# A change to a kernel

A Trainium2 kernel in Tile. Each change is traced through the code before it is run; then its result is given, and at the end why.

## The inputs

From the reference program:

~~~python
D_MODEL = 1024
BATCH = 1
SEQ = 256
DEPTH = 2
GRID_W = 64
CTX_LEN = 256
Q_BLOCK = 128
ROPE_THETA = 10000.0
NORM_EPS = 1e-6
N_MOD = 6
GQA_HEADS = 8
GQA_KV_HEADS = 2
GQA_GROUP = GQA_HEADS // GQA_KV_HEADS
GQA_HEAD_DIM = 64
GQA_WIDTH = GQA_HEADS * GQA_HEAD_DIM
LRU_WIDTH = 512
LRU_BLOCKS = 8
LRU_BLOCK_W = LRU_WIDTH // LRU_BLOCKS
CONV_WIDTH = 4
CONV_PAD = (1, 2)
LRU_C = 8.0
MLA_HEADS = 8
MLA_NOPE = 64
MLA_ROPE = 32
MLA_V = 64
MLA_Q_LORA = 384
MLA_KV_LORA = 256
MLA_WIDTH = MLA_HEADS * MLA_V
N_BRANCHES = 3
IN_WIDTHS = (GQA_WIDTH, GQA_KV_HEADS * GQA_HEAD_DIM, GQA_KV_HEADS * GQA_HEAD_DIM, LRU_WIDTH, LRU_WIDTH,
             MLA_Q_LORA, MLA_KV_LORA, MLA_ROPE, N_BRANCHES * D_MODEL)
IN_WIDTH = sum(IN_WIDTHS)
N_EXPERTS = 16
N_GROUPS = 4
EXPERTS_PER_GROUP = N_EXPERTS // N_GROUPS
TOPK_GROUPS = 1
GROUP_SCORE_TOPK = 2
TOP_K = 2
EXPERT_FF = 512
ROUTED_SCALE = 1.0
kernel_name = 'hybrid_gqa_rglru_mla_moe_prefix'
~~~

The reference program's inputs, by name, type and shape:

~~~text
x: float32 [1, 256, 1024]
c: float32 [1, 1024]
ctx: float32 [1, 256, 1024]
c_ctx: float32 [1024]
w_mod: float32 [2, 1024, 6144]
b_mod: float32 [2, 6144]
norm_mix: float32 [2, 1024]
norm_ffn: float32 [2, 1024]
w_in: float32 [2, 1024, 5536]
gqa_q_norm: float32 [2, 64]
gqa_k_norm: float32 [2, 64]
conv_w: float32 [2, 4, 512]
conv_b: float32 [2, 512]
lru_w_a: float32 [2, 2, 8, 64, 64]
lru_b_a: float32 [2, 2, 512]
lru_w_i: float32 [2, 2, 8, 64, 64]
lru_b_i: float32 [2, 2, 512]
lru_lam: float32 [2, 2, 512]
mla_q_a_norm: float32 [2, 384]
mla_w_qb: float32 [2, 384, 768]
mla_kv_a_norm: float32 [2, 256]
mla_w_kvb: float32 [2, 256, 1024]
w_branch_attn: float32 [2, 512, 1024]
w_branch_lru: float32 [2, 512, 1024]
w_branch_mla: float32 [2, 512, 1024]
w_out: float32 [2, 1024, 1024]
router_w: float32 [1024, 16]
router_bias: float32 [16]
moe_w_gate: float32 [2, 16, 1024, 512]
moe_w_up: float32 [2, 16, 1024, 512]
moe_w_down: float32 [2, 16, 512, 1024]
final_norm: float32 [1024]
~~~

## The kernel

This version passes the check below. Parts that the changes do not touch are left out, as marked.

~~~python
# ... lines 1 to 3 stand in the diff
import concourse.tile as tile
from concourse import mybir
from concourse.bass import ds
F32 = mybir.dt.float32
F32R = mybir.dt.float32r
BF = mybir.dt.bfloat16
I32 = mybir.dt.int32
AF = mybir.ActivationFunctionType
OP = mybir.AluOpType
# ... lines 13 to 19 left out
NE = 16
# ... lines 21 to 24 left out
WG = 2048
SPLIT = 512
NS = 2
ND = NE - NS
DCAP = (192,) + (128,) * 4 + (64,) * 9
ROWS = (NS * 128 + sum(DCAP), NE * 64)
# ... lines 31 to 36 stand in the diff
    ("cosg", 128), ("sing", 128), ("cosm", 64), ("sinm", 64),
    ("gqk", 512), ("iota", 128), ("rbias", 16), ("tok", 4), ("rw", 256),
    ("xe", 64), ("xi", 16), ("dcap", 14), ("dbase", 14), ("adj", 16),
]
_OFF, _o = {}, 0
for _n, _w in _FIELDS:
# ... lines 43 to 48 stand in the diff
        e = ctx.enter_context
        self.const = e(tc.tile_pool(name="const", bufs=1))
        self.small = e(tc.tile_pool(name="small", bufs=4))
        self.mp = e(tc.tile_pool(name="modp", bufs=2))
        self.wp = e(tc.tile_pool(name="wp", bufs=4))
        self.sp = e(tc.tile_pool(name="split", bufs=4))
        self.ps = e(tc.tile_pool(name="ps", bufs=1, space=PSUM))
# ... lines 56 to 61 stand in the diff
    def acc(self):
        return self.ps.tile([128, 512], F32, name="acc", bufs=4)
    def at(self):
        return self.ps.tile([128, 512], F32, name="at", bufs=2)
    def tp(self):
        return self.ps.tile([128, 512], F32, name="tp", bufs=2)
    def load(self, src, k):
        n = src.shape[-1]
        w = self.wp.tile([128, WG], F32, name="w")
        self.nc.sync.dma_start(w[:, :n], src)
        return w[:, :n].rearrange("p (k n) -> p k n", k=k)
    def copy(self, out, in_):
        self.flip ^= 1
        if self.flip:
# ... lines 76 to 81 stand in the diff
        nc.tensor.matmul(acc, ah, bl, start=False, stop=False)
        nc.tensor.matmul(acc, al, bh, start=False, stop=stop)
    def rstd(self, ss, n, width):
        nc = self.nc
        v = self.small.tile([128, 8], F32, name="rv")
        r = self.small.tile([128, 8], F32, name="rr")
# ... lines 88 to 90 left out
    def split(self, src):
        nc = self.nc
        m, n = src.shape[1:]
        h = self.sp.tile([128, SPLIT], F32R, name="wh")[:, :m * n].rearrange("p (m n) -> p m n", m=m)
        l = self.sp.tile([128, SPLIT], F32R, name="wl")[:, :m * n].rearrange("p (m n) -> p m n", m=m)
        nc.scalar.copy(h, src)
        nc.vector.tensor_sub(l, src, h.bitcast(F32))
        return h, l
    def proj_pairs(self, parts, lh, ll, evac):
        n = parts[0][0].shape[2]
        kc = sum(h.shape[1] for h, _ in parts)
        for pair in ((0, 1), (2, 3)):
            accs = {t: self.acc() for t in pair}
            kk = 0
            for h, l in parts:
                for k in range(h.shape[1]):
                    for t in pair:
                        a = slice(t * 128, (t + 1) * 128)
                        self.mm3(accs[t][:, :n], lh[:, kk, a], ll[:, kk, a], h[:, k, :], l[:, k, :],
                                 kk == 0, kk == kc - 1)
                    kk += 1
            for t in pair:
                evac(t, accs[t])
# ... lines 114 to 120 stand in the diff
        step = max(1, SPLIT // n)
        kk = 0
        for w in ws:
            for k0 in range(0, w.shape[1], step):
# ... lines 125 to 131 stand in the diff
        for t in tiles:
            evac(t, accs[t])
# ... lines 134 to 140 stand in the diff
            for i in range(4):
                k = k0 + i
                nc.tensor.matmul(a[:, :n], h[:, i, :], hh[:, k, t0:], start=k == 0, stop=False)
                nc.tensor.matmul(a[:, :n], h[:, i, :], hl[:, k, t0:], start=False, stop=False)
                nc.tensor.matmul(a[:, :n], l[:, i, :], hh[:, k, t0:], start=False, stop=k == kc - 1)
        return a[:, :n]
    def setup(self):
        nc, const = self.nc, self.const
        self.cp = const.tile([128, NCONST], F32, name="cp")
        nc.scalar.dma_start(self.cp, self.I["cpack"])
# ... lines 151 to 169 left out
        with self.pool("setup") as T:
# ... lines 171 to 181 left out
            nc.scalar.activation(x, z, AF.Exp, scale=-1.0)
# ... lines 183 to 197 left out
    def mod_group(self, l, g):
        for _ in self.mod_steps(l, g):
            pass
    def mod_steps(self, l, g):
        nc = self.nc
        bias = self.mp.tile([128, 512], F32, name="mb")
        nc.scalar.dma_start(bias, self.I["bmod"][l, g])
        ps = self.acc()
        for k in range(KC):
            w = self.load(self.I["wmod"][l, g, k], 4)
            for j in range(4):
                nc.tensor.matmul(ps[32 * j:32 * j + 32, :], self.cs[:, k, :], w[:, j, :],
                                 start=k == 0, stop=k == KC - 1, tile_position=(0, 32 * j))
            if k < KC - 1:
                yield
        row = self.mp.tile([128, 512], F32, name="mb")
        nc.vector.tensor_add(row, ps, bias)
        if g:
            nc.gpsimd.dma_start(self.modd[l][g - 1], row)
            yield
            return
        tp = self.tp().rearrange("p (q r) -> p q r", q=4)
        for q in range(4):
            nc.tensor.transpose(tp[:, q, :], row[:, q * 128:(q + 1) * 128], self.ident)
        v = tp.rearrange("p q (j r) -> p j q r", r=32)
        A = self.const.tile([128, 2, 8], F32, name=f"modA{l}")
        B = self.const.tile([128, 2, 8], F32, name=f"modB{l}")
        gm = self.c("gmix").rearrange("p (l j q) -> p l j q", l=2, j=2)[:, l]
        for s in range(2):
            Av = A[:, s].rearrange("p (j q) -> p j q", j=2)
# ... lines 228 to 230 left out
        self.modAB[l] = (A, B)
        yield
    def mod_row(self, dst, l, g, j0, s):
        t = self.modd[l][g - 1]
        src = bass.AP(tensor=t.tensor, offset=t.offset + (32 * j0 + s) * 512, ap=[[0, 128], [32 * 512, 2], [1, 512]])
        self.nc.gpsimd.dma_start(dst.rearrange("p (j n) -> p j n", j=2), src)
# ... lines 237 to 242 left out
    def first_h(self, hp):
        nc = self.nc
        self.xT = hp.tile([128, 8, 512], F32, name="xT", bufs=1)
        for t in range(4):
# ... lines 247 to 250 left out
            for k0 in (0, 4):
# ... lines 252 to 255 left out
                self.copy(self.xT[:, k0:k0 + 4, t * 128:(t + 1) * 128], tp.rearrange("p (k q) -> p k q", q=128))
    def first_mod(self, hh, hl):
        nc = self.nc
        A, B = self.modAB[0]
        for k in range(KC):
            f = self.xT[:, k]
            for s in range(2):
                c = slice(s * 256, (s + 1) * 256)
                if s:
                    nc.scalar.activation(f[:, c], f[:, c], AF.Identity, scale=A[:, s, k:k + 1], bias=B[:, s, k:k + 1])
                else:
                    nc.vector.tensor_scalar(f[:, c], f[:, c], A[:, s, k:k + 1], B[:, s, k:k + 1],
                                            op0=OP.mult, op1=OP.add)
            nc.scalar.copy(hh[:, k, :], f)
            nc.vector.tensor_sub(hl[:, k, :], f, hh[:, k, :].bitcast(F32))
    def next_h(self, hp, x, t, l, hh, hl):
        nc = self.nc
        A, B = self.modAB[l]
# ... lines 274 to 278 left out
        for k0 in (0, 4):
# ... lines 280 to 282 left out
            for k in range(k0, k0 + 4):
                c = slice((k - k0) * 128, (k - k0 + 1) * 128)
                if k % 2:
                    nc.scalar.activation(f[:, k], tp[:, c], AF.Identity, scale=A[:, s, k:k + 1], bias=B[:, s, k:k + 1])
                else:
                    nc.vector.tensor_scalar(f[:, k], tp[:, c], A[:, s, k:k + 1], B[:, s, k:k + 1],
                                            op0=OP.mult, op1=OP.add)
        c = slice(t * 128, (t + 1) * 128)
        nc.scalar.copy(hh[:, :, c], f)
        nc.vector.tensor_sub(hl[:, :, c], f, hh[:, :, c].bitcast(F32))
    def zero_extra(self, l):
        zt = self.mp.tile([128, 512], F32, name="mb")
        self.nc.gpsimd.memset(zt, 0.0)
# ... lines 296 to 302 stand in the diff
        q0 = 256 if lat else 0
        for pr, (ha, hb) in enumerate(pairs):
            pts = {h: pool.tile([128, 4, 256], F32, name="pt", bufs=2) for h in (ha, hb)}
            for qi in range(2):
                sc = {}
                for h in (ha, hb):
# ... lines 309 to 314 stand in the diff
                    ri = self.small.tile([128, 1], F32, name="ri")
                    p = pool.tile([128, 512], F32, name="p", bufs=3)
                    nc.vector.tensor_reduce(nm, sc[h][:, :nk], axis=AX.X, op=OP.max, negate=True)
                    nc.scalar.activation(p[:, :nk], sc[h][:, :nk], AF.Exp, bias=nm, accum_out=sm)
                    nc.vector.reciprocal(ri, sm)
                    nc.vector.tensor_scalar(p[:, :nk], p[:, :nk], ri, None, op0=OP.mult)
                    tp = self.tp()
                    for c in range(nkc):
                        nc.tensor.transpose(tp[:, c * 128:(c + 1) * 128], p[:, c * 128:(c + 1) * 128], self.ident)
                    self.copy(pts[h][:, :nkc, qi * 128:(qi + 1) * 128],
                              tp[:, :nk].rearrange("p (c q) -> p c q", q=128))
            o = self.acc()
            for c in range(nkc):
                for i, h in enumerate((ha, hb)):
# ... lines 329 to 335 stand in the diff
        nc = self.nc
        self.qT = G.tile([128, 4, 512], F32, name="qT")
        self.kT = G.tile([128, 2, 512], F32, name="kT")
        self.vg = G.tile([128, 4, 128], F32, name="vg")
        gqk = self.c("gqk").rearrange("p (l f d) -> p l f d", l=2, f=4)[:, l]
        tb = G.tile([128, 2, 2, 2, 64], F32, name="tb")
        gs = G.tile([128, 64], F32, name="gs")
# ... lines 343 to 375 left out
        def put_kv(t, a):
            self.copy(self.vg[:, t, :], a[:, 128:256])
# ... lines 378 to 380 left out
            dst = slice(t * 128, (t + 1) * 128)
            for i in range(2):
                for j in range(2):
                    self.copy(self.kT[j * 64:(j + 1) * 64, i, dst], tp[i * 64:(i + 1) * 64, :128])
        def put_q(t, a):
            qn = norm_rope(a, t, 8, 0)
            tp = self.tp()
            for i in range(4):
                nc.tensor.transpose(tp[:, i * 128:(i + 1) * 128], qn[:, i * 128:(i + 1) * 128], self.ident)
# ... lines 390 to 401 stand in the diff
        for m in range(4):
            if m % 2 == 0:
                w = self.load(self.I["wx"][l, m // 2], 16)
            a = self.proj_ch(w[:, m % 2 * 8:m % 2 * 8 + 8], hh, hl, 0)
            nc.scalar.copy(zxp[:, m, :, 1:257], a.rearrange("p (s t) -> p s t", s=2))
        n = 512 - t0
        for m in range(4):
            if m % 2 == 0:
                w = self.load(self.I["wy"][l, m // 2], 16)
            a = self.proj_ch(w[:, m % 2 * 8:m % 2 * 8 + 8], hh, hl, t0)
            s = T.tile([128, 512], F32, name="sq")
            nc.scalar.activation(s[:, :n], a, AF.Square)
# ... lines 414 to 421 stand in the diff
        nc.scalar.dma_start(lw.rearrange("p a b c d -> p (a b c d)"), self.I["wlru"][l])
        cw = self.c("convw").rearrange("p (l m j) -> p l m j", l=2, m=4)
        cb = self.c("convb").rearrange("p (l m) -> p l m", l=2)
        for m in range(4):
            u = T.tile([128, 512], F32, name="u")
            u2 = u.rearrange("p (s t) -> p s t", s=2)
            nc.vector.tensor_scalar(u2, zxp[:, m, :, 0:256], cw[:, l, m, 0:1], cb[:, l, m:m + 1],
                                    op0=OP.mult, op1=OP.add)
            for j in range(1, 4):
                nc.vector.scalar_tensor_tensor(u2, zxp[:, m, :, j:j + 256], cw[:, l, m, j:j + 1], u2,
# ... lines 432 to 436 left out
            for d in range(2):
                ix = (l * 2 + d) * 4 + m
                for gi, (dst, hb) in enumerate(((tr, self.hba), (ti, self.hbi))):
                    g = self.at()
                    for i in range(2):
                        s = slice(i * 64, (i + 1) * 64)
                        nc.tensor.matmul(g[s, :], lw[s, d, gi, m, :], u[s, :], start=True, stop=True)
                    nc.scalar.activation(dst[:, d, :], g, AF.Tanh, scale=0.5, bias=hb[:, ix:ix + 1])
# ... lines 445 to 450 stand in the diff
            nc.scalar.activation(b, b, AF.Sqrt)
# ... lines 452 to 457 stand in the diff
                y = x[:, d, s]
                return y[:, ::-1] if d else y
            for d in range(2):
# ... lines 461 to 471 stand in the diff
        cos = self.c("cosm").rearrange("p (t d) -> p t d", t=2)[:, t - 2]
        sin = self.c("sinm").rearrange("p (t a b d) -> p t a b d", t=2, a=2, b=2)[:, t - 2]
        v1 = t1[:, :nh].rearrange("p h (a b d) -> p h a b d", a=2, b=2)
        v0 = z.rearrange("p h (a b d) -> p h a b d", a=2, b=2)
        for a in range(2):
# ... lines 477 to 481 left out
    def mla_in(self, l, M, T, hh, hl, tiles):
# ... lines 483 to 490 left out
        def norm(a, n, dst):
# ... lines 492 to 495 left out
            nc.vector.tensor_scalar(dst, a, r[:, 0:1], None, op0=OP.mult)
        def put_ck(t, a):
            nc.scalar.copy(self.kr[:, t, :], a[:, 256:288])
# ... lines 499 to 503 left out
        def flip(src, n, tl, g, dh, dl):
            t0 = tl[0] * 128
            for j in range(n):
                tp = self.tp()
                for t in tl:
                    nc.tensor.transpose(tp[:, t * 128:(t + 1) * 128], src[:, t, j * 128:(j + 1) * 128], self.ident)
                f = T.tile([128, 512], F32, name="mf")
                nc.vector.tensor_scalar(f[:, t0:], tp[:, t0:], g[:, j:j + 1], None, op0=OP.mult)
                nc.scalar.copy(dh[:, j, t0:], f[:, t0:])
# ... lines 513 to 522 stand in the diff
        kms, qms = {}, {}
        def put_k(t, a):
            km = T.tile([128, 4, 96], F32, name="km", bufs=4)
            a3 = a.rearrange("p (h d) -> p h d", d=128)
            self.copy(km[:, :, 0:64], a3[:, :, 0:64])
            nc.gpsimd.tensor_copy(km[:, :, 64:96], self.kr[:, t:t + 1, :].to_broadcast([128, 4, 32]))
            self.copy(vm[:, t], a3[:, :, 64:128])
            kms[t] = km
        def put_q(t, a):
            qm = T.tile([128, 4, 96], F32, name="km", bufs=4)
            nc.scalar.activation(qm.rearrange("p h d -> p (h d)"), a[:, :384], AF.Copy, scale=MLA_SCALE)
            if t >= 2:
                self.rope_m(T, qm[:, :, 64:96], t, 4)
            qms[t] = qm
        def flip(src, dst, tl):
            t0 = min(tl) * 128
            for h in range(4):
                tp = self.tp()
                for t in tl:
# ... lines 542 to 574 stand in the diff
        ws = [[self.load(self.I["wout"][l, n, i], 4) for i in range(2)] for n in range(2)]
        rt = self.routing_tiles(XP, nt)
        nf = self.I["nffn"]
        rw = self.c("rw").rearrange("p (k e) -> p k e", e=32)
        with self.pool("am", side="right") as T:
            G = {}
            def rows(s):
# ... lines 582 to 589 left out
                G[s] = (g1, A2, B2)
            ssq = {}
            def proj(s, n):
                cols = slice(n * 512, (n + 1) * 512)
                def put(t, a):
                    y = T.tile([128, 512], F32, name="ytmp")
                    nc.vector.scalar_tensor_tensor(y, a, 0.5, G[s][0][:, cols], op0=OP.mult, op1=OP.mult)
                    nc.vector.tensor_add(x[t][:, cols], x[t][:, cols], y)
# ... lines 598 to 604 stand in the diff
                lg = T.tile([128, 2, NE], F32, name="lg")
                for i in range(2):
                    t = 2 * s + i
                    ss = self.small.tile([128, 1], F32, name="ss")
                    nc.vector.tensor_add(ss, ssq[t][:, 0:1], ssq[t][:, 1:2])
                    r = self.rstd(ss, 1, D)
                    for n in range(2):
                        cols = slice(n * 512, (n + 1) * 512)
# ... lines 613 to 619 left out
                        nc.scalar.copy(h2T[:, n * 4:n * 4 + 4, i * 128:(i + 1) * 128],
                                       tp.rearrange("p (k q) -> p k q", q=128))
                    nc.gpsimd.dma_start(self.h2d[l][(t - tiles[0]) * 128:(t - tiles[0] + 1) * 128], h2[t])
# ... lines 623 to 634 left out
                self.choose(T, rt, lg, 2 * s - tiles[0])
# ... lines 636 to 665 left out
    def choose(self, T, rt, lg, i0):
        nc = self.nc
        V = nc.vector
        t2 = slice(i0, i0 + 2)
        def tl(name, *shape):
            return T.tile([128, 2] + list(shape), F32, name="c" + name)
        sc = tl("sc", NE)
        sel = tl("sel", NE)
        nc.scalar.activation(sc, lg, AF.Tanh, scale=0.5)
# ... lines 675 to 688 left out
        def first_max(src, n, dst):
# ... lines 690 to 696 left out
            V.tensor_tensor(dst, cd[:, :, :n], mx[:, :, None].to_broadcast([128, 2, n]), op=OP.is_equal)
# ... lines 698 to 702 left out
        o1, o2 = rt["oh1"][:, t2], rt["oh2"][:, t2]
        first_max(sel, NE, o1)
        V.scalar_tensor_tensor(sel, o1, -10.0 * BIG, sel, op0=OP.mult, op1=OP.add)
        first_max(sel, NE, o2)
        V.tensor_add(rt["asg"][:, t2], o1, o2)
        pr, w1, w2, tot = tl("pr", NE), tl("w1", 1), tl("w2", 1), tl("tot", 1)
        V.tensor_mul(pr, o1, sc)
        V.tensor_reduce(w1, pr, axis=AX.X, op=OP.add)
        V.tensor_mul(pr, o2, sc)
        V.tensor_reduce(w2, pr, axis=AX.X, op=OP.add)
# ... lines 713 to 716 left out
    def ranks(self, l, T, rt, i0):
        nc = self.nc
        V = nc.vector
        ps = self.at()
# ... lines 721 to 725 left out
        t2 = slice(i0, i0 + 2)
# ... lines 727 to 730 left out
        pr = T.tile([128, 2, NE], F32, name="spr2")
        V.scalar_tensor_tensor(st, rt["rk"][:, t2], float(NE), self.c("iota")[:, None, :NE].to_broadcast([128, 2, NE]),
                               op0=OP.mult, op1=OP.add)
        for oh, n in (("oh1", "pt1"), ("oh2", "pt2")):
            fl = T.tile([128, 2], F32, name="sfl2")
            V.tensor_mul(pr, st, rt[oh][:, t2])
            V.tensor_reduce(fl, pr, axis=AX.X, op=OP.add)
            V.tensor_copy(rt[n][:, t2], fl)
        for i in (i0, i0 + 1):
            for n in ("pt1", "pt2"):
# ... lines 741 to 744 left out
                rt["sc"].append(q)
    def slots(self, l, T, rt, nt):
# ... lines 747 to 760 left out
        else:
# ... lines 762 to 778 left out
            for dst, src in ((cap, "dcap"), (base, "dbase")):
                V.tensor_mul(cm, pm, self.c(src)[:, None, :].to_broadcast(full))
                V.tensor_reduce(dst[:, NS:], cm, axis=AX.X, op=OP.add)
# ... lines 782 to 791 left out
        on = T.tile([128, nb], F32, name="xon")
# ... lines 793 to 799 left out
        V.tensor_tensor_scan(po1, on, fl1, 0.0, op0=OP.mult, op1=OP.add)
# ... lines 801 to 808 left out
        pr = T.tile([128, nt, NE], F32, name="spr")
# ... lines 810 to 813 left out
        for j in range(XJ):
            V.scalar_tensor_tensor(pr, ra, 128.0 * j, dl[:, j][:, None, :].to_broadcast(full), op0=OP.is_ge, op1=OP.mult)
            V.tensor_add(sy, sy, pr)
        for oh, dst in (("oh1", "py1"), ("oh2", "py2")):
            V.tensor_mul(pr, sy, rt[oh])
            V.tensor_reduce(fl, pr, axis=AX.X, op=OP.add)
            V.tensor_copy(rt[dst], fl)
# ... lines 821 to 848 left out
    def pick(self, T, h2, cols, put):
        nc = self.nc
        nt = len(h2)
        oh = T.tile([128, len(h2), 128], F32, name="oh", bufs=1)
        iota = self.c("iota")
        for t in range(nt):
            for c, s in cols:
                nc.vector.tensor_scalar(oh[:, t, s], iota[:, :s.stop - s.start], c[:, t], None, op0=OP.is_equal)
        for k0 in (0, 4):
            tp = self.tp()
            for k in range(4):
                for t in range(nt):
                    nc.tensor.matmul(tp[:, k * 128:(k + 1) * 128], h2[t][:, (k0 + k) * 128:(k0 + k + 1) * 128],
                                     oh[:, t], start=t == 0, stop=t == nt - 1)
            put(k0, tp.rearrange("p (k q) -> p k q", q=128))
    def full_x(self, T):
# ... lines 865 to 867 left out
        def put(k0, t3):
            nc.scalar.copy(xh[:, k0:k0 + 4], t3)
            nc.vector.tensor_sub(xl[:, k0:k0 + 4], t3, xh[:, k0:k0 + 4].bitcast(F32))
        return xh, xl, put
    def full_gather(self, l, T, T2, idx):
        nc = self.nc
        xg = self.gather(l, T2, idx, 128)
        xh, xl, put = self.full_x(T)
        for k0 in (0, 4):
# ... lines 877 to 879 left out
            put(k0, tp.rearrange("p (k q) -> p k q", q=128))
        return xh, xl
    def full_in(self, T, x, ws):
# ... lines 883 to 885 left out
        for a, w2 in ((ga, ws[0]), (ua, ws[1])):
# ... lines 887 to 893 left out
    def full_out(self, T, Y, act, wd, dst):
# ... lines 895 to 901 left out
        nc.scalar.copy(ah, t3)
# ... lines 903 to 909 left out
        nc.scalar.copy(yo[:, 0:512], ya[0])
        nc.vector.tensor_copy(yo[:, 512:], ya[1])
        nc.gpsimd.dma_start(dst, yo)
# ... lines 913 to 921 left out
    def half_in(self, T, xT, ws):
        nc = self.nc
        a = self.acc()
        for k in range(8):
            for i in range(2):
                nc.tensor.matmul(a[i * 64:i * 64 + 64], xT[:, k], ws[i][k // 4][:, k % 4], start=k == 0, stop=k == 7,
# ... lines 928 to 932 left out
    def half_out(self, T, Y, act, wd, dst):
# ... lines 934 to 945 left out
        nc.scalar.copy(yo, a)
        for i in range(2):
            nc.gpsimd.dma_start(dst[:, i * 512:(i + 1) * 512], yo[i * 64:i * 64 + 64])
    def moe(self, l, rt, h2, hs):
        nc = self.nc
        I = self.I
# ... lines 952 to 957 left out
        else:
            plan = [(("e", e), 128, e * 128) for e in range(NS)]
            row = NS * 128
            by = []
            for p in range(ND):
                by.append((("p", p), DCAP[p], row))
                row += DCAP[p]
# ... lines 965 to 969 left out
        with ExitStack() as st:
# ... lines 971 to 974 left out
            if l == 0:
                for i in range(NS):
                    xh, xl, put = self.full_x(T)
                    self.pick(T, h2, [(rt["rm"][:, :, i:i + 1], slice(0, 128))], put)
                    xs0.append((xh, xl))
                hs.close()
            T2 = e(self.pool("moe2", 2))
            todo = []
            for (kind, i), n, row in plan:
                if kind == "e":
                    ws = [[self.wload(I[m][l, i, h], 2 if m == "moed" else 4) for h in range(2)] for m in names]
                    idx = None
                else:
                    ex = nc.values_load(rt["perm"][0:1, i:i + 1], engines=eng, min_val=0, max_val=NE - 1)
                    ws = [[self.wload(I[m][l][ds(ex, 1), h].rearrange("a p n -> p (a n)"), 2 if m == "moed" else 4)
# ... lines 990 to 992 left out
                if n >= 128:
                    xs = xs0[i] if idx is None else self.full_gather(l, T, T2, idx[0])
                    act = self.full_in(T, xs, ws)
                    new.append((self.full_out, T, act, ws[2], yd[row:row + 128]))
                if n % 128:
                    if idx is not None:
                        xs = self.half_gather(l, T2, idx[n // 128][:64])
                    else:
                        if i % 2 == 0:
                            xT = T2.tile([128, 8, 128], F32, name="xT")
                            self.pick(T, h2, [(rt["rm"][:, :, i + j:i + j + 1], slice(64 * j, 64 * j + 64))
# ... lines 1004 to 1006 left out
                    act = self.half_in(T, xs, ws)
                    new.append((self.half_out, T2, act, ws[2], yd[row + n - 64:row + n]))
                for f, P, act, wd, dst in todo:
                    f(P, T, act, wd, dst)
                todo = new
            for f, P, act, wd, dst in todo:
                f(P, T, act, wd, dst)
# ... lines 1014 to 1016 left out
            with self.tc.For_i(0, n, 1) as i:
# ... lines 1018 to 1022 left out
                ws = [[self.wload(I[m][l][ds(e, 1), h].rearrange("a p n -> p (a n)"), 2 if m == "moed" else 4)
                       for h in range(2)] for m in names]
                act = self.full_in(T, self.full_gather(l, T, T2, ix[:, 0:1]), ws)
                self.full_out(T, T, act, ws[2], yd[ds(i * 128 + ROWS[l], 128)])
    def combine(self, l, T, x, rt, i, t, g2):
        nc = self.nc
        ys = []
        for n in ("py1", "py2"):
# ... lines 1031 to 1033 left out
            ys.append(y)
        nc.scalar.activation(ys[0], ys[0], AF.Copy, scale=rt["w1"][:, i, :])
# ... lines 1036 to 1039 left out
    def xsrc(self, l, t):
        if l == 0:
            return (self.I["ctx"] if t < 2 else self.I["x"])[(t % 2) * 128:(t % 2 + 1) * 128]
        return self.xd[t * 128:(t + 1) * 128]
    def pool(self, name, bufs=1, **kw):
        return self.tc.tile_pool(name=name, bufs=bufs, reuse_waits="tile", **kw)
    def layer(self, l, mix, hh, hl, kv, finish):
        nc = self.nc
# ... lines 1048 to 1076 stand in the diff
            self.zero_extra(l)
# ... lines 1078 to 1088 stand in the diff
            hs = ExitStack()
            HP = hs.enter_context(self.pool("h2p", side="right"))
            h2 = {t: HP.tile([128, D], F32, name=f"h2{t}") for t in tiles}
            rt = self.after_mix(l, XP, tiles, mh, ml, x, h2)
            mg.close()
            mix.close()
            self.moe(l, rt, [h2[t] for t in tiles], hs)
            hs.close()
            return finish(x, rt)
    def hpair(self):
        mix = ExitStack()
        MX = mix.enter_context(self.pool("mix"))
        return (mix,) + tuple(MX.tile([128, 8, 512], F32R, name=n) for n in ("hh", "hl"))
    def run(self):
        nc = self.nc
        self.setup()
        mix, hh, hl = self.hpair()
        with self.pool("hpool") as hp:
            self.first_h(hp)
            self.mod_group(0, 0)
            self.mods = (s for l, g in ((0, 1), (0, 2), (1, 0), (1, 1), (1, 2)) for s in self.mod_steps(l, g))
            kv = self.split_kv(0)
            self.first_mod(hh, hl)
        def between(x, rt):
            mix, hh, hl = self.hpair()
            kv = self.split_kv(1)
            with self.pool("cmb") as T:
# ... lines 1116 to 1118 left out
                for t in range(4):
# ... lines 1120 to 1122 left out
                    self.next_h(T, x[t], t, 1, hh, hl)
            return mix, hh, hl, kv
        def last(x, rt):
            with self.pool("cmb") as T:
# ... lines 1127 to 1129 left out
                f = self.I["fnorm"]
# ... lines 1131 to 1138 left out
        state = self.layer(0, mix, hh, hl, kv, between)
# ... lines 1140 to 1143 left out
def _rope(np, dim):
    quarter = dim // 4
    f32 = np.float32
    inv = (f32(10000.0) ** (-np.arange(quarter, dtype=f32) / f32(quarter))).astype(f32)
    p = np.arange(256)
    r, c = (p // 64).astype(f32)[:, None] * inv, (p % 64).astype(f32)[:, None] * inv
    cos = np.concatenate([np.cos(r), np.cos(r), np.cos(c), np.cos(c)], 1)
    sin = np.concatenate([-np.sin(r), np.sin(r), -np.sin(c), np.sin(c)], 1)
    return cos.astype(f32), sin.astype(f32)
def pack(np, i):
    f32 = np.float32
    g = {k: np.asarray(v, dtype=f32) for k, v in i.items()}
    A = np.ascontiguousarray
    out = {}
    fld = {}
    def chan(a, lead):
        n = a.shape[-1] // 128
        a = a.reshape(lead + (n, 128))
        return np.moveaxis(a, -1, 0).reshape(128, -1)
    def rows(a):
        return np.broadcast_to(np.asarray(a, f32).reshape(1, -1), (128, np.size(a)))
    fld["ident"] = np.eye(128, dtype=f32)
    fld["tri"] = np.triu(np.ones((128, 128), f32), 1)
    fld["cs"] = np.stack([g["c_ctx"].reshape(8, 128), g["c"].reshape(8, 128)], -1).transpose(1, 0, 2).reshape(128, 16)
    fld["gmix"] = chan(g["norm_mix"], (2,))
    fld["convw"] = np.moveaxis(g["conv_w"].reshape(2, 4, 4, 128), 3, 0).transpose(0, 1, 3, 2).reshape(128, 32)
# ... lines 1170 to 1172 left out
    for n, dim in (("g", 64), ("m", 32)):
        cos, sin = _rope(np, dim)
        for nm, t in (("cos", cos), ("sin", sin)):
            fld[nm + n] = t.reshape(2, 128, dim).transpose(1, 0, 2).reshape(128, 2 * dim)
    def swap(a):
        return a.reshape(2, 2, 2, 16)[:, :, ::-1].reshape(2, 64)
    q, k = g["gqa_q_norm"], g["gqa_k_norm"]
    fld["gqk"] = rows(np.stack([q, swap(q), k, swap(k)], 1))
    fld["iota"] = rows(np.arange(128))
    fld["rbias"] = rows(g["router_bias"])
    fld["tok"] = (np.arange(128)[:, None] + 128 * np.arange(4)[None]).astype(f32)
    rw = np.zeros((128, 8, 32), f32)
    rw[:, :, :16] = g["router_w"].reshape(8, 128, 16).transpose(1, 0, 2)
    fld["rw"] = rw.reshape(128, 256)
    fld["xe"] = rows(np.tile(np.arange(16), XJ))
    fld["xi"] = rows(np.arange(1, XL + 1))
    fld["dcap"] = rows(np.array(DCAP))
    fld["dbase"] = rows(NS * 128 + np.cumsum((0,) + DCAP[:-1]))
    fld["adj"] = rows(np.arange(16)[::-1])
    out["cpack"] = A(np.concatenate([fld[n].reshape(128, w) for n, w in _FIELDS], 1).astype(f32))
    out["x"], out["ctx"] = A(g["x"][0]), A(g["ctx"][0])
    out["nffn"], out["fnorm"] = A(g["norm_ffn"]), A(g["final_norm"])
    w = g["w_mod"].reshape(2, 8, 128, 3, 2048)
    out["wmod"] = A(w.transpose(0, 3, 1, 2, 4))
    b = np.zeros((2, 3, 4, 32, 512), f32)
    b[:, :, :, 0:2] = g["b_mod"].reshape(2, 3, 4, 1, 512)
    out["bmod"] = b.reshape(2, 3, 128, 512)
    cuts = np.cumsum([512, 128, 128, 512, 512, 384, 256, 32])
    zq, zk, zv, zx, zy, zcq, zck, zkr, zg = np.split(g["w_in"], cuts, axis=2)
    def kp(a, h=1):
        l, kk, n = a.shape
        a = A(a.reshape(l, h, kk // 128 // h, 128, n).transpose(0, 1, 3, 2, 4)).reshape(l, h, 128, -1)
        return a if h > 1 else a[:, 0]
    def mkp(a):
        l, kk, n = a.shape
        a = a.reshape(l, kk // 128, 128, n // 256, 2, 128)
        return A(a.transpose(0, 3, 2, 4, 1, 5)).reshape(l, n // 256, 128, -1)
# ... lines 1210 to 1219 stand in the diff
    lw = np.stack([g["lru_w_a"], g["lru_w_i"]], 2)
    lw = lw.reshape(2, 2, 2, 4, 2, 64, 64).transpose(0, 4, 5, 1, 2, 3, 6)
    out["wlru"] = A(lw).reshape(2, 128, 1024)
    for n, m, kk in (("moeg", "moe_w_gate", 4), ("moeu", "moe_w_up", 4), ("moed", "moe_w_down", 2)):
        a = g[m]
        out[n] = A(a.reshape(2, 16, 2, kk, 128, -1).transpose(0, 1, 2, 4, 3, 5)).reshape(2, 16, 2, 128, 2048)
    return out
def kernel(**inputs):
    import numpy as np
    import concourse.bacc as bacc
    from concourse.bass_utils import run_bass_kernel_spmd
    nc = bacc.Bacc("TRN2", target_bir_lowering=False, num_devices=1)
    arrays = {f"in_{n}_dram": a for n, a in pack(np, inputs).items()}
    ins = {n[3:-5]: nc.dram_tensor(n, a.shape, mybir.dt.from_np(a.dtype), kind="ExternalInput").ap()
# ... lines 1234 to 1238 left out
    return r.results[0]["out_0_dram"].reshape(1, 256, D)
~~~

## The check

Each version is built for the chip and then run in the instruction-level simulator with its race detector on. The run must end, and the outputs must be finite and agree with the reference within bounds. A version can fail by a data race, a semaphore race, a deadlock, NaN or inf, wrong values, a read of memory that it has not written, or a refusal by the build. The simulator fills memory that was never written with NaN and refuses most reads of bytes that still belong to an earlier tile. Tile gives a tile its slot at its first write; tiles of one tag take their slots in the order in which the code first writes them, while other ready work may be reordered; a deadlock over slots is found when the kernel is built. The race detector takes semaphore waits and drains, with what follows from them, as order. Queue order serves between TensorE's matmuls and transposes, except in the row-tile case below; on another engine it does not order a compute instruction's write after an earlier compute instruction's read, whatever the distance. It also counts as data races, when nothing orders them, two engines on one PSUM bank and 32-partition quadrant, reads included; two matmuls from different row tiles of one tiling mode into one bank and quadrant; and two Pool instructions in which different Q7 cores both read or both write the same 16 partitions, the cores being counted from each operand's start partition. A wait on an engine's compute instruction covers its earlier compute instructions. Most reads of SBUF or PSUM bytes last written under another tensor's name are refused, padding included.

## Change 1, to the kernel above

~~~diff
--- before.py
+++ after.py
@@ -1,3 +1,5 @@
+import collections
+import itertools
 import math
 from contextlib import ExitStack
 import concourse.bass as bass
@@ -31,6 +33,7 @@
 XB = (9, 7)
 XL = 16
 XJ = 4
+FILL = ((0.25, 1.0, 0.5), (1.0, 2.0, 0.5))
 _FIELDS = [
     ("ident", 128), ("tri", 128), ("cs", 16), ("gmix", 16), ("convw", 32), ("convb", 8),
     ("ba", 16), ("bi", 16), ("lam", 16), ("gcq", 6), ("gckv", 4),
@@ -43,6 +46,11 @@
     _OFF[_n] = (_o, _w)
     _o += _w
 NCONST = _o
+def some(gen, n):
+    for i in range(n):
+        next(gen, None)
+        if i % 2:
+            yield
 class Net:
     def __init__(self, tc, ins, out, ctx):
         self.tc, self.nc, self.I, self.out, self.ctx = tc, tc.nc, ins, out, ctx
@@ -56,6 +64,7 @@
         self.dr = e(tc.tile_pool(name="dr", bufs=1, space=DRAM))
         self.flip = 0
         self.modAB = {}
+        self.units, self.rate, self.credit = iter(()), 0, 0
     def c(self, name):
         o, w = _OFF[name]
         return self.cp[:, o:o + w]
@@ -76,6 +85,17 @@
             self.nc.scalar.copy(out, in_)
         else:
             self.nc.vector.tensor_copy(out, in_)
+    def feed(self, rate, *units):
+        self.drain()
+        self.units, self.rate, self.credit = itertools.chain(*units), rate, 0.0
+    def fill(self):
+        self.credit += self.rate
+        while self.credit >= 1:
+            self.credit -= 1
+            next(self.units, None)
+    def drain(self):
+        for _ in self.units:
+            pass
     def mm3(self, acc, ah, al, bh, bl, start, stop):
         nc = self.nc
         nc.tensor.matmul(acc, ah, bh, start=start, stop=False)
@@ -114,7 +134,7 @@
     def split_kv(self, l):
         w = self.load(self.I["wkv"][l], 8)
         return [self.split(w[:, k:k + 2]) for k in range(0, 8, 2)]
-    def proj_tok(self, ws, lh, ll, tiles, evac):
+    def proj_tok(self, ws, lh, ll, tiles, evac, first=0):
         accs = {t: self.acc() for t in tiles}
         n = ws[0].shape[2]
         kc = sum(w.shape[1] for w in ws)
@@ -125,7 +145,7 @@
                 h, l = self.split(w[:, k0:min(k0 + step, w.shape[1])])
                 for k in range(h.shape[1]):
                     for t in tiles:
-                        a = slice(t * 128, (t + 1) * 128)
+                        a = slice((t - first) * 128, (t - first + 1) * 128)
                         self.mm3(accs[t][:, :n], lh[:, kk, a], ll[:, kk, a], h[:, k, :], l[:, k, :],
                                  kk == 0, kk == kc - 1)
                     kk += 1
@@ -134,7 +154,7 @@
     def proj_ch(self, w, hh, hl, t0):
         nc = self.nc
         a = self.acc()
-        n = 512 - t0
+        n = hh.shape[2] - t0
         kc = w.shape[1]
         for k0 in range(0, kc, 4):
             h, l = self.split(w[:, k0:k0 + 4])
@@ -296,7 +316,7 @@
         for b in range(XB[l]):
             for n in range(2):
                 self.nc.gpsimd.dma_start(self.yd[l][ROWS[l] + b * 128:ROWS[l] + (b + 1) * 128, n * 512:(n + 1) * 512], zt)
-    def attend(self, pool, lat, pairs, qT, kT, v, dst, p0):
+    def attend(self, pool, lat, pairs, qT, kT, v, dst, p0, t0):
         nc = self.nc
         nk = 512 if lat else 256
         nkc = nk // 128
@@ -309,6 +329,7 @@
                     sc[h] = self.at()
                     nc.tensor.matmul(sc[h][:, :nk], qT(h)[:, q0 + qi * 128:q0 + (qi + 1) * 128], kT(h)[:, :nk],
                                      start=True, stop=True)
+                self.fill()
                 for h in (ha, hb):
                     nm = self.small.tile([128, 1], F32, name="nm")
                     sm = self.small.tile([128, 1], F32, name="sm")
@@ -329,7 +350,7 @@
                     nc.tensor.matmul(o[i * 64:(i + 1) * 64, :256], v(c, h), pts[h][:, c, :], start=c == 0,
                                      stop=c == nkc - 1)
             oh, ol = dst
-            oh, ol = oh[:, p0 + pr, q0:q0 + 256], ol[:, p0 + pr, q0:q0 + 256]
+            oh, ol = oh[:, p0 + pr, q0 - t0:q0 - t0 + 256], ol[:, p0 + pr, q0 - t0:q0 - t0 + 256]
             nc.scalar.copy(oh, o[:, :256])
             nc.vector.tensor_sub(ol, o[:, :256], oh.bitcast(F32))
     def gqa_in(self, l, G, T, hh, hl, tiles, kv):
@@ -390,12 +411,12 @@
             self.copy(self.qT[:, :, t * 128:(t + 1) * 128], tp.rearrange("p (i q) -> p i q", q=128))
         self.proj_pairs(kv, hh, hl, put_kv)
         self.proj_tok([self.load(self.I["wq"][l, i], 4) for i in range(2)], hh, hl, tiles, put_q)
-    def gqa_attend(self, T, lat, og):
+    def gqa_attend(self, T, lat, og, t0):
         def part(h):
             return slice((h % 2) * 64, (h % 2) * 64 + 64)
         self.attend(T, lat, [(2 * i, 2 * i + 1) for i in range(4)],
                     lambda h: self.qT[part(h), h // 2, :], lambda h: self.kT[part(h), h // 4, :],
-                    lambda c, h: self.vg[:, c, (h // 4) * 64:(h // 4) * 64 + 64], og, 0)
+                    lambda c, h: self.vg[:, c, (h // 4) * 64:(h // 4) * 64 + 64], og, 0, t0)
     def lru_in(self, l, zxp, gl, T, hh, hl, t0):
         nc = self.nc
         nc.vector.memset(zxp, 0.0)
@@ -414,8 +435,8 @@
             nc.vector.tensor_scalar(s[:, :n], s[:, :n], 0.044715, 1.0, op0=OP.mult, op1=OP.add)
             nc.vector.tensor_mul(s[:, :n], s[:, :n], a)
             nc.scalar.activation(s[:, :n], s[:, :n], AF.Tanh, scale=GELU_C)
-            nc.vector.scalar_tensor_tensor(gl[:, m, t0:], s[:, :n], 1.0, a, op0=OP.add, op1=OP.mult)
-    def lru(self, l, zxp, gl, T, out, need_ctx):
+            nc.vector.scalar_tensor_tensor(gl[:, m], s[:, :n], 1.0, a, op0=OP.add, op1=OP.mult)
+    def lru(self, l, zxp, gl, T, out, t0):
         nc = self.nc
         oh, ol = out
         lw = T.tile([128, 2, 2, 4, 64], F32, name="lw", bufs=1)
@@ -445,6 +466,7 @@
                 hp, hn = self.hp4[:, ix:ix + 1], self.hn4[:, ix:ix + 1]
                 nc.scalar.activation(a[:, d, :], tr[:, d, :], AF.Exp, scale=hn, bias=hn)
                 nc.scalar.activation(tr[:, d, :], tr[:, d, :], AF.Tanh, scale=hp, bias=hp)
+                self.fill()
             nc.vector.tensor_mul(b, a, a)
             for d in range(2):
                 nc.vector.scalar_tensor_tensor(b[:, d], b[:, d], 1.0, tr[:, d], op0=OP.add, op1=OP.mult)
@@ -452,6 +474,7 @@
             for d in range(2):
                 nc.vector.scalar_tensor_tensor(ti[:, d], ti[:, d], 1.0, u, op0=OP.add, op1=OP.mult)
                 nc.vector.scalar_tensor_tensor(b[:, d], b[:, d], 0.5, ti[:, d], op0=OP.mult, op1=OP.mult)
+            self.fill()
             hs = T.tile([128, 2, 512], F32, name="lhs")
             cx, lt = slice(0, 256), slice(256, 512)
             def rv(x, d, s):
@@ -461,11 +484,11 @@
                 nc.vector.tensor_tensor_scan(rv(hs, d, cx), rv(a, d, cx), rv(b, d, cx), 0.0, op0=OP.mult, op1=OP.add)
                 end = hs[:, 0, 255:256] if d == 0 else hs[:, 1, 0:1]
                 nc.vector.tensor_tensor_scan(rv(hs, d, lt), rv(a, d, lt), rv(b, d, lt), end, op0=OP.mult, op1=OP.add)
-            t0 = 0 if need_ctx else 256
             nc.vector.tensor_add(hs[:, 0, t0:], hs[:, 0, t0:], hs[:, 1, t0:])
-            nc.vector.scalar_tensor_tensor(u[:, t0:], hs[:, 0, t0:], 0.5, gl[:, m, t0:], op0=OP.mult, op1=OP.mult)
-            nc.scalar.copy(oh[:, m, t0:], u[:, t0:])
-            nc.vector.tensor_sub(ol[:, m, t0:], u[:, t0:], oh[:, m, t0:].bitcast(F32))
+            nc.vector.scalar_tensor_tensor(u[:, t0:], hs[:, 0, t0:], 0.5, gl[:, m], op0=OP.mult, op1=OP.mult)
+            nc.scalar.copy(oh[:, m], u[:, t0:])
+            nc.vector.tensor_sub(ol[:, m], u[:, t0:], oh[:, m].bitcast(F32))
+            self.fill()
     def rope_m(self, T, z, t, nh):
         nc = self.nc
         t1 = T.tile([128, 4, 32], F32, name="rm")
@@ -513,10 +536,13 @@
                 nc.vector.tensor_sub(dl[:, j, t0:], f[:, t0:], dh[:, j, t0:].bitcast(F32))
         self.proj_tok([self.load(self.I["wck"][l, i], 4) for i in range(2)], hh, hl, range(4), put_ck)
         self.proj_tok([self.load(self.I["wcq"][l, i], 4) for i in range(2)], hh, hl, tiles, put_cq)
+        self.fill()
         flip(ckn, 2, list(range(4)), self.c("gckv")[:, 2 * l:2 * l + 2], self.ckh, self.ckl)
+        self.fill()
         flip(cqn, 3, list(tiles), self.c("gcq")[:, 3 * l:3 * l + 3], self.cqh, self.cql)
     def mla_half(self, l, half, T, tiles, om):
         nc = self.nc
+        t0 = tiles[0] * 128
         qmT = T.tile([96, 4, 512], F32, name="qmT", bufs=1)
         kmT = T.tile([96, 4, 512], F32, name="kmT", bufs=1)
         vm = T.tile([128, 4, 4, 64], F32, name="vm", bufs=1)
@@ -542,33 +568,47 @@
                     nc.tensor.transpose(tp[:96, t * 128:(t + 1) * 128], src[t][:, h, :], self.ident)
                 self.copy(dst[:, h, t0:], tp[:96, t0:])
         self.proj_tok([self.load(self.I["wkvb"][l, half], 2)], self.ckh, self.ckl, range(4), put_k)
+        self.fill()
         flip(kms, kmT, list(range(4)))
         self.proj_tok([self.load(self.I["wqb"][l, half], 3)], self.cqh, self.cql, tiles, put_q)
+        self.fill()
         flip(qms, qmT, list(tiles))
         for lat in ((False, True) if 0 in tiles else (True,)):
             self.attend(T, lat, [(0, 1), (2, 3)], lambda h: qmT[:, h, :], lambda h: kmT[:, h, :],
-                        lambda c, h: vm[:, c, h, :], om, half * 2)
-    def merge(self, l, T, b, hh, hl, o, t0, m, mh=None, ml=None):
+                        lambda c, h: vm[:, c, h, :], om, half * 2, t0)
+    def gates(self, l, b, hh, hl, t0, T, th):
         nc = self.nc
         n = 512 - t0
-        oh, ol = o
         for dt in range(8):
             if l == 0:
-                for _ in range(2):
-                    next(self.mods, None)
-            w = self.load(self.I["wgb"][l, b, dt], 12)
-            z = self.proj_ch(w[:, :8], hh, hl, t0)
-            th = T.tile([128, 512], F32, name="th")
-            nc.scalar.activation(th[:, :n], z, AF.Tanh, scale=0.5)
-            p = self.proj_ch(w[:, 8:], oh, ol, t0)
-            md = m[:, dt, t0:]
-            dst = th[:, :n] if b else md
-            nc.vector.scalar_tensor_tensor(dst, th[:, :n], 1.0, p, op0=OP.add, op1=OP.mult)
-            if b:
-                nc.vector.tensor_add(md, md, th[:, :n])
-            if b == 2:
-                nc.scalar.copy(mh[:, dt, t0:], md)
-                nc.vector.tensor_sub(ml[:, dt, t0:], md, mh[:, dt, t0:].bitcast(F32))
+                next(self.mods, None)
+            if dt % 2 == 0:
+                w = self.load(self.I["wg"][l, b, dt // 2], 16)
+            z = self.proj_ch(w[:, dt % 2 * 8:dt % 2 * 8 + 8], hh, hl, t0)
+            dst = th[:, dt] if th is not None else T.tile([128, n], F32, name="th")
+            nc.scalar.activation(dst, z, AF.Tanh, scale=0.5)
+            yield dst
+    def branch(self, l, b, o, T, th, m, mh=None, ml=None):
+        nc = self.nc
+        oh, ol = o
+        n = oh.shape[2]
+        for dt in range(8):
+            if dt % 4 == 0:
+                w = self.load(self.I["wb"][l, b, dt // 4], 16)
+            g = next(th)
+            p = self.proj_ch(w[:, dt % 4 * 4:dt % 4 * 4 + 4], oh, ol, 0)
+            md = m[:, dt]
+            if b == 0:
+                nc.vector.scalar_tensor_tensor(md, g, 1.0, p, op0=OP.add, op1=OP.mult)
+            else:
+                nc.vector.scalar_tensor_tensor(g, g, 1.0, p, op0=OP.add, op1=OP.mult)
+                if b == 1:
+                    nc.vector.tensor_add(md, md, g)
+                else:
+                    nc.vector.tensor_add(g, md, g)
+                    nc.scalar.copy(mh[:, dt], g)
+                    nc.vector.tensor_sub(ml[:, dt], g, mh[:, dt].bitcast(F32))
+            yield
     def after_mix(self, l, XP, tiles, mh, ml, x, h2):
         nc = self.nc
         nt = len(tiles)
@@ -598,7 +638,7 @@
                     if n == 0:
                         ssq[t] = self.small.tile([128, 2], F32, name="ssq")
                     nc.scalar.activation(h2[t][:, cols], x[t][:, cols], AF.Square, accum_out=ssq[t][:, n:n + 1])
-                self.proj_tok(ws[n], mh, ml, (2 * s, 2 * s + 1), put)
+                self.proj_tok(ws[n], mh, ml, (2 * s, 2 * s + 1), put, tiles[0])
             def post(s):
                 _, A2, B2 = G[s]
                 h2T = T.tile([128, 8, 256], F32, name="h2T")
@@ -1048,29 +1088,52 @@
         need_ctx = l == 0
         tiles = list(range(4)) if need_ctx else [2, 3]
         t0 = tiles[0] * 128
+        n = 512 - t0
         mg = ExitStack()
         MT = mg.enter_context(self.pool("mt", 2))
         MM = mg.enter_context(self.pool("mm"))
-        m = MM.tile([128, 8, 512], F32, name="m")
+        m = MM.tile([128, 8, n], F32, name="m")
+        ths = [m] + [MM.tile([128, 8, n], F32, name=f"th{b}") if l else None for b in (1, 2)]
+        gates = [self.gates(l, b, hh, hl, t0, MT, ths[b]) for b in range(3)]
+        ready = collections.deque()
+        def known(b):
+            return (ths[b][:, dt] for dt in range(8))
+        def ahead(gen, n):
+            for _ in range(n):
+                ready.append(next(gen))
+                yield
+        def turn(gen):
+            while True:
+                yield ready.popleft() if ready else next(gen)
         def pair(pool, b):
-            return tuple(pool.tile([128, 4, 512], F32R, name=f"o{p}{b}") for p in "hl")
+            return tuple(pool.tile([128, 4, n], F32R, name=f"o{p}{b}") for p in "hl")
         with self.pool("o0") as O0:
             o0 = pair(O0, 0)
             with self.pool("lruz") as Z:
                 zxp = Z.tile([128, 4, 2, 259], F32, name="zxp")
-                gl = Z.tile([128, 4, 512], F32, name="gl")
+                gl = Z.tile([128, 4, n], F32, name="gl")
                 with self.pool("gqa1") as G1, self.pool("gqa", 2) as G:
                     self.gqa_in(l, G1, G, hh, hl, tiles, kv)
                     self.lru_in(l, zxp, gl, G, hh, hl, t0)
+                    self.feed(FILL[l][0], gates[0])
                     if need_ctx:
-                        self.gqa_attend(G, False, o0)
-                    self.gqa_attend(G, True, o0)
+                        self.gqa_attend(G, False, o0, t0)
+                    self.gqa_attend(G, True, o0, t0)
                 right = ExitStack()
                 o1 = pair(right.enter_context(self.pool("o1", side="right")), 1)
+                rest = [self.units]
+                self.units = iter(())
+                more = [gates[1], gates[2]] if l else [some(self.mods, 16), ahead(gates[1], 2)]
+                self.feed(FILL[l][1], *rest, self.branch(l, 0, o0, MT, known(0), m), *more)
                 with self.pool("lru") as L:
-                    self.lru(l, zxp, gl, L, o1, need_ctx)
-            self.merge(l, MT, 0, hh, hl, o0, t0, m)
+                    self.lru(l, zxp, gl, L, o1, t0)
+            rest = [self.units]
+            self.units = iter(())
+            if l == 0:
+                self.units = rest[0]
+                self.drain()
         o2 = pair(right.enter_context(self.pool("o2", side="right")), 2)
+        self.feed(FILL[l][2], *rest, self.branch(l, 1, o1, MT, known(1) if l else turn(gates[1]), m))
         with self.pool("mla") as M:
             with self.pool("mla1", 2) as T:
                 self.mla_in(l, M, T, hh, hl, tiles)
@@ -1078,11 +1141,12 @@
             with self.pool("mla2", 2) as T:
                 for half in range(2):
                     self.mla_half(l, half, T, tiles, o2)
-        self.merge(l, MT, 1, hh, hl, o1, t0, m)
+        self.drain()
         mr = mg.enter_context(self.pool("mrg"))
-        mh = mr.tile([128, 8, 512], F32R, name="mh")
-        ml = mr.tile([128, 8, 512], F32R, name="ml")
-        self.merge(l, MT, 2, hh, hl, o2, t0, m, mh, ml)
+        mh = mr.tile([128, 8, n], F32R, name="mh")
+        ml = mr.tile([128, 8, n], F32R, name="ml")
+        self.feed(0, self.branch(l, 2, o2, MT, known(2) if l else gates[2], m, mh, ml))
+        self.drain()
         right.close()
         with self.pool("xp", side="right") as XP:
             x = {t: XP.tile([128, D], F32, name=f"x{t}") for t in tiles}
@@ -1210,10 +1274,10 @@
     out["wq"], out["wkv"] = kp(zq, 2), A(kp(np.concatenate([zk, zv], 2)))
     out["wck"], out["wcq"] = kp(np.concatenate([zck, zkr], 2), 2), kp(zcq, 2)
     out["wx"], out["wy"] = mkp(zx), mkp(zy)
-    gt = zg.reshape(2, 8, 128, 3, 8, 128).transpose(0, 3, 4, 2, 1, 5)
+    gt = zg.reshape(2, 8, 128, 3, 4, 2, 128).transpose(0, 3, 4, 2, 5, 1, 6)
+    out["wg"] = A(gt).reshape(2, 3, 4, 128, 2048)
     br = np.stack([g["w_branch_attn"], g["w_branch_lru"], g["w_branch_mla"]], 1)
-    br = br.reshape(2, 3, 4, 128, 8, 128).transpose(0, 1, 4, 3, 2, 5)
-    out["wgb"] = A(np.concatenate([gt, br], 4)).reshape(2, 3, 8, 128, 1536)
+    out["wb"] = A(br.reshape(2, 3, 4, 128, 2, 4, 128).transpose(0, 1, 4, 3, 5, 2, 6)).reshape(2, 3, 2, 128, 2048)
     out["wout"] = A(g["w_out"].reshape(2, 2, 4, 128, 2, 512).transpose(0, 4, 1, 3, 2, 5)).reshape(2, 2, 2, 128, 2048)
     out["wkvb"] = A(g["mla_w_kvb"].reshape(2, 2, 128, 2, 512).transpose(0, 3, 2, 1, 4)).reshape(2, 2, 128, 1024)
     out["wqb"] = A(g["mla_w_qb"].reshape(2, 3, 128, 2, 384).transpose(0, 3, 2, 1, 4)).reshape(2, 2, 128, 1152)
~~~

### Trace

1. Hunks in order.
- Imports, `FILL` rates, `some` (advances a generator, yields every second step).
- `feed`, `fill`, `drain`: interleave generator units; `feed` drains first.
- `proj_tok` gets `first`; `proj_ch` takes `n` from `hh.shape[2]`.
- `attend` gets `t0` and a `fill()` between the score matmuls (tag `at`) and the softmax.
- `lru_in`, `lru`: `gl`, `oh`, `ol` narrowed to n columns; four `fill()` per m.
- `mla_in`, `mla_half`: `fill()` after projections.
- `merge` becomes `gates` (tags `w`, `wh`, `wl`, `acc`, `th`) and `branch` (writes `m`, `mh`, `ml`).
- `after_mix` passes `tiles[0]`.
- `layer`: `m`, `th1`, `th2` in pool `mm`, deque `ready`, four feeds.
- `pack`: `wgb` split into `wg` and `wb`.

2. Layouts. `wg` axes become (l, b, dt//2, p, dt%2, k, col), so the 16 blocks are `dt%2*8+k`, matching `w[:, dt % 2 * 8:dt % 2 * 8 + 8]`. `wb` axes are (l, b, dt//4, p, dt%4, k, col), matching `dt % 4 * 4`. Both are 2048 wide, equal to `WG`. Consistent.

3. Narrowed indices, layer 1: t0=256, n=256. `attend` writes `q0 - t0` = 0 to 256 of `o0`. `proj_ch(..., oh, ol, 0)` gives n=256; with `hh` it gives 512-256. `proj_tok(..., tiles[0])` maps tiles 2, 3 to columns 0:128 and 128:256 of `mh`. In `mla_half` the inner `flip` assigns its own local `t0`, leaving the outer value intact.

4. Unit counts, layer 0, feed 1. `attend` fills twice per pair: 4 pairs × 2 × 2 calls = 16 fills × 0.25 = 4 units. Gates dt 0..3 write `m[:, dt]`; each calls `next(self.mods)`: mods steps 1 to 4.

5. Feed 2, rate 1.0, 16 fills. The chain is 4 remaining gates, 8 `branch` 0 units, `some` with 8 yields, 2 `ahead`: 22 units. Inside `lru` run gates dt 4..7 (mods 5 to 8), branch 0 entirely, and 4 yields of `some` (mods 9 to 16). `if l == 0` drains the rest: mods 17 to 24, then `ahead` (mods 25, 26). Branch 0 reads `m[:, dt]` after every gate wrote it and `o0` after both attends; the in-place op has identical input and output. All reads of `o0` are traced before pool `o0` closes.

6. Feed 3, rate 0.5. Fills: 2 in `mla_in`, then per half 2 + 2×2×2 = 10, total 22, so 11 credits for 8 branch-1 units. Units fire on fills 2, 4, ..., 16. Units dt 0, 1 pop `ready`; dt 2..7 run gates (mods 27 to 32) on fills 6, 8, 10, 12, 14, 16. `gates[2]` runs mods 33 to 40. `mod_steps` yields 7+1 = 8 times per group, five groups make 40, so `modAB[1]` (step 24) and all `modd` rows are traced by the end of layer 0's merge. Tag `th` has 2 slots: both held by `ahead`, each freed by its branch unit before the next gate writes one. No cycle there.

7. New hazard: tiles now live across yields while foreign code allocates the same tag. Tag `w` has 4 slots (`wp`, `bufs=4`), first written in code order. A held `w` is safe only if three slots suffice for the others. Tag `acc` has 4 slots, and `mod_steps` holds `ps = self.acc()` from its first matmul (step 1 of a group) to `tensor_add(row, ps, bias)` (step 8).

8. `acc` in feed 1. Group (0,1) opens at mods 1 and closes at mods 8. In between come `proj_ch` and `o = self.acc()`, one tile each, each released by an evacuation that needs nothing later. Three free slots are ample.

9. `acc` in feed 3. Group order: (0,1) is steps 1 to 8, (0,2) 9 to 16, (1,0) 17 to 24, (1,1) 25 to 32. Group (1,1) opens in `ahead`: step 25 writes `ps` with k=0, step 26 with k=1. Its closing step 32 is traced at fill 16, inside the second `mla_half`. So this `ps` holds one slot throughout `mla_in`.

10. Does `mla_in` fit in three slots? Its call is `self.proj_tok([...wck...], hh, hl, range(4), put_ck)`. `accs = {t: self.acc() for t in tiles}` makes four tiles, `for t in tiles` inside the k loop writes all four at kk=0, and `evac` comes only after the last kk. In the old code mods advanced 16 steps per `merge`, two whole groups, so no `ps` was open here.

11. Slots come at first write and other work may be reordered, so can the scheduler escape? Two escapes need testing. First: finish tile 0 over all kk, evacuate, reuse its slot for tile 3. Second: finish `ps` early.

12. First escape. `wck` is 288 wide (256+32), so `step = max(1, 512 // 288)` = 1 and there are 8 splits. Tags `wh`, `wl` have 4 slots each (`split`, `bufs=4`). Split 0 is released only after all its readers, including the `mm3` for t=3 at kk=0. Split 4 needs a slot among those of splits 0..3, each read by a t=3 matmul. Those matmuls need the fourth `acc` slot. Tiles 0..2 cannot complete without splits 4..7. The escape is shut.

13. Second escape. `ps` needs k=2..7, each with `self.load(self.I["wmod"]...)` of tag `w`, traced from fill 6 onward. By tag order those loads are first written after the two `wck` loads, two `wcq` loads, the `wb` load, `wkvb` and `wqb`. Slots: the `wg` tile loaded at gates[1] dt 0 has its last read at dt 1 and frees. `wck` half 0 feeds splits 0..3 and frees. `wck` half 1 feeds splits 4..7 and is stuck. The two `wcq` tiles need splits that come after split 7 in tag order, so they are stuck. The `wb` load takes the fourth slot and also waits on later splits. `wkvb` gets no slot, so no later `wmod` load does.

14. The cycle: `ps` waits on `wmod` k=2, which waits on a `w` slot, which waits on split 4, which waits on the t=3 matmul, which waits on an `acc` slot held by `ps` and three unfinished accumulators. It holds in every ordering allowed.

15. Remaining places. Layer 1: feed 1 runs 8 gates in 8 fills; feed 2 at rate 2.0 has 32 credits for 24 units, so `th1`, `th2` are written before `known(1)`, `known(2)` read them, and `o0` is consumed inside `lru`. No `ps` is open there. SBUF: layer 0 keeps its sizes; layer 1 has three 8 KiB tiles against one of 16 KiB, while `o`, `gl`, `mh`, `ml` halve. The total cannot be formed, since pool contents are left out. The body of `mla_in` before the projections is left out too.

16. Weighing. Layouts, indices and write-before-read close. The slot cycle of steps 9 to 14 in layer 0's `mla_in` is certain and arises during scheduling, before any simulation could expose a race. The forecast is a deadlock over `acc` slots found at build.

Verdict before the run: it deadlocks (chance of passing: 6 in 100).

### Result

The version deadlocked.

~~~text
DeadlockException: Deadlock detected!
Tile wh_2642 (needed by I-2644, InstTensorCopy from kernel.py::116) is waiting for a slot of tag 'wh' (without tag= or offset=, a tile's tag is its name) of pool 'split' (bufs=4); all of that tag's slots are held by wh_2578, wh_2594, wh_2610, wh_2626.
Tile acc_2577 (needed by I-2591, InstMatmult from kernel.py::101) is waiting for a slot of tag 'acc' (without tag= or offset=, a tile's tag is its name) of pool 'ps' (bufs=4); all of that tag's slots are held by acc_2466, acc_2574, acc_2575, acc_2576.
Tile w_3017 (needed by I-3018, InstDMACopy from kernel.py::80) is waiting for a slot of tag 'w' (without tag= or offset=, a tile's tag is its name) of pool 'wp' (bufs=4); all of that tag's slots are held by w_2572, w_2756, w_2758, w_2942.
If the tiles on a line above must be live at the same time, raise bufs= for their tag or give some of them another tag.
  line 1300, in kernel: with tile.TileContext(nc) as tc:
~~~

## Trying a fix

Step 14 found it: acc_2466 is the open `ps`, acc_2574 to acc_2576 are three `wck` accumulators, acc_2577 is the fourth, wh_2642 is split 4, and w_3017 is `wkvb`, ahead of the needed `wmod` load. No modulation group may be open across `mla_in` or `mla_half`.

~~~diff
--- before.py
+++ after.py
@@ -581,5 +581,5 @@
         n = 512 - t0
         for dt in range(8):
-            if l == 0:
+            if l == 0 and b != 1:
                 next(self.mods, None)
             if dt % 2 == 0:
@@ -1124,5 +1124,5 @@
                 rest = [self.units]
                 self.units = iter(())
-                more = [gates[1], gates[2]] if l else [some(self.mods, 16), ahead(gates[1], 2)]
+                more = [gates[1], gates[2]] if l else [some(self.mods, 24), ahead(gates[1], 2)]
                 self.feed(FILL[l][1], *rest, self.branch(l, 0, o0, MT, known(0), m), *more)
                 with self.pool("lru") as L:
~~~

`gates[0]` takes steps 1 to 8, `some` 9 to 32, `gates[2]` 33 to 40. Group (1,1) closes before `mla_in`; group (1,2) opens after `mla_half`. All four `acc` slots are then free for `range(4)`. Tag `w` never has more than four tiles live in code order, and both `th` tiles are freed in turn. What remains is layer 1's space total and left-out lines, or a race that the deadlock hid. Chance of passing: 82 in 100.

The patched version passed the check.

The run confirms that closing group (1,1) before `mla_in` removes the deadlock; the patched version was not run on a chip. The patch cures the fault and gives up `mods` steps beside MLA. The cause asks too much with "or `mla_half`": there `wkvb` makes two splits and `wqb` three, fewer than four slots, so accumulators can finish and free slots. By that count only `mla_in`, whose two projections make eight splits each, needed the group closed; no version with a group open across `mla_half` alone was run.

## Why change 1 failed

A `proj_tok` over four tiles can run on three free `acc` slots if its splits fit the four `wh` and `wl` slots, since one tile can then finish early; with eight splits it cannot. That follows from `bufs=4` and from first writes in code order. Nor can `ps` finish first: its next `wmod` load comes behind `wkvb` in tag `w`, whose four slots are held by loads that wait for those splits. Before the change, layer 0's first `merge`, the only one ahead of `mla_in`, advanced 16 steps, two whole groups, so no `ps` was open in `mla_in`.

On a chip. The build stops while the instructions are being ordered, so no program exists and nothing reaches a chip.

The trace in hindsight. Steps 9 to 14 decided it. Step 9 found the group opened by `ahead`, step 10 set four accumulators against three free slots, and steps 12 and 13 shut both escapes. Step 10's 16 steps per `merge` hold for the first two only; the third found 8 of the 40 left, which does not touch `mla_in`. Step 13's four holders of `w` are likely those the message lists, since it gives ids only. Step 15 left the SBUF total unformed and the start of `mla_in` unread; the failure does not depend on either, and the patched version keeps the same `mm` tiles.

To carry over. When a generator that holds a pool tile across its yields is interleaved with other code, count where its open span falls and check that the remaining `bufs` of that tag cover the most tiles the foreign code needs live at once. Where they do not, test whether in-order first writes of other tags block both the holder and the foreign code from finishing early.
